# A change to a kernel

A Trainium2 kernel in raw Bass. Each change is traced through the code before it is run; then its result is given, and at the end why.

## The inputs

From the reference program:

~~~python
D_MODEL = 1024
BATCH = 1
SEQ = 128
DEPTH = 2
DEC_BATCH = 1
DEC_SEQ = 512
PAST_LEN = 256
GRID_W = 64
MLA_HEADS = D_MODEL // 128
MLA_NOPE = 64
MLA_ROPE = 32
MLA_V = 64
MLA_Q_RANK = 384
MLA_KV_RANK = 256
ROPE_BASE = 10000.0
Q_BLOCK = 128
HG_HEADS = D_MODEL // 256
HG_DK = 64
HG_DV = 64
HG_CHUNK = 16
HG_Z_CLIP = 60.0
MASK_NEG = -1e30
RW_HEADS = D_MODEL // 256
RW_HD = 64
RW_W_RANK = 64
RW_A_RANK = 64
RW_G_RANK = 128
RW_GN_EPS = 64e-5
N_EXPERTS = 16
EXPERT_FF = 1024
EC_FACTOR = 2
MLA_WIDTH = MLA_HEADS * MLA_V
HG_KW = HG_HEADS * HG_DK
HG_WIDTH = HG_HEADS * HG_DV
RW_WIDTH = RW_HEADS * RW_HD
MIX_WIDTH = MLA_WIDTH + HG_WIDTH + RW_WIDTH
MLA_COLS = MLA_Q_RANK + MLA_KV_RANK + MLA_ROPE
HG_COLS = 3 * HG_KW + 2 * HG_WIDTH
RW_COLS = 3 * RW_WIDTH + 2 * RW_W_RANK + 2 * RW_A_RANK + RW_G_RANK
IN_COLS = MLA_COLS + HG_COLS + RW_COLS
DEEPNORM_ALPHA = (2 * DEPTH) ** 0.25
DEEPNORM_BETA = (8 * DEPTH) ** -0.25
LN_EPS = 1e-5
RMS_EPS = 1e-6
~~~

The reference program's inputs, by name, type and shape:

~~~text
x_prompt: float32 [1, 128, 1024]
x_sample: float32 [1, 512, 1024]
cache_ckv: float32 [1, 2, 256, 256]
cache_krope: float32 [1, 2, 256, 32]
state_hgrn: float32 [1, 2, 2, 4, 64, 64]
state_rwkv: float32 [1, 2, 2, 4, 64, 64]
c: float32 [1, 1024]
c_ctx: float32 [1024]
ada_w: float32 [2, 1024, 6144]
ada_b: float32 [2, 6144]
w_in: float32 [2, 1024, 3104]
mla_q_norm: float32 [2, 384]
mla_w_uq: float32 [2, 384, 768]
mla_kv_norm: float32 [2, 256]
mla_w_ukv: float32 [2, 256, 1024]
hg_lb_logits: float32 [2, 2, 256]
hg_norm: float32 [2, 256]
rw_mu: float32 [2, 2, 1152]
rw_w0: float32 [2, 2, 256]
rw_w2: float32 [2, 2, 64, 256]
rw_a0: float32 [2, 2, 256]
rw_a2: float32 [2, 2, 64, 256]
rw_g2: float32 [2, 128, 256]
rw_k_k: float32 [2, 256]
rw_k_a: float32 [2, 256]
rw_r_k: float32 [2, 256]
rw_gn_w: float32 [2, 256]
rw_gn_b: float32 [2, 256]
w_out: float32 [2, 1024, 1024]
ln_g: float32 [2, 2, 1024]
ln_b: float32 [2, 2, 1024]
router: float32 [2, 1024, 16]
ex_w1: float32 [2, 16, 1024, 1024]
ex_w3: float32 [2, 16, 1024, 1024]
ex_w2: float32 [2, 16, 1024, 1024]
~~~

## The kernel

This version passes the check below. Parts that the changes do not touch are left out, as marked.

~~~python
from contextlib import ExitStack
import numpy as np
import concourse.bass as bass
from concourse import mybir
F32 = mybir.dt.float32
U32 = mybir.dt.uint32
ALU = mybir.AluOpType
ACT = mybir.ActivationFunctionType
AX = mybir.AxisListType.X
P = 128
DEPTH, DM, NPR, NSM = 2, 1024, 128, 512
NTOK = NPR + NSM
TILES = NTOK // P
# ... lines 14 to 20 left out
HH, HD = 4, 64
HG0 = MLA_COLS
RW0 = HG0 + 5 * HH * HD
NRW = 9
NE, FF = 16, 1024
CAPS, CAPP = 2 * NSM // NE, 2 * NPR // NE
CAP = CAPS + CAPP
# ... lines 28 to 34 stand in the diff
SCALE = float(QK) ** -0.5
PAD = NTOK + 3
TOKC = MLA_COLS + HH * HD
HGT = 6
WRING = 6
def pad_at(n):
    return n + 1 + (n >= NPR)
def constants():
# ... lines 43 to 48 left out
        same = s // (2 * h) == t // (2 * h)
# ... lines 50 to 52 left out
    for dr in range(2):
# ... lines 54 to 67 left out
    blk = (s // C == t // C).astype(np.float32)
# ... lines 69 to 91 left out
    return {
        "ident": np.eye(P, dtype=np.float32), "rwl": rwl.reshape(P, -1), "hgf": hgf, "rwm": rwm.reshape(P, -1),
        "blk": blk, "rope": rope.reshape(P, -1), "rot": rot, "turned": turned, "reset": reset.reshape(P, -1), "iota": iota,
        "base": base,
    }
PC = {}
# ... lines 98 to 103 left out
def layout(i):
# ... lines 105 to 115 left out
    out = {
# ... lines 117 to 128 left out
        "prow": np.concatenate([f(n) for n in ("mla_kv_norm", "rw_gn_w", "rw_gn_b")], -1),
# ... lines 130 to 145 left out
    def __init__(self, eng, sem, at=0):
        self.eng, self.sem, self.n = eng, sem, at
    def add(self, ins):
        self.n += 1
        ins.then_inc(self.sem, 1)
        return self.n
    def join(self):
        self.eng.wait_ge(self.sem, self.n)
    def link(self, ins):
        self.add(ins)
        self.join()
def program(nc, d, o, depth=DEPTH):
    ctx = ExitStack()
    used = []
    with ctx:
# ... lines 161 to 167 left out
        ident = sb("ident_sb", [P, P])
        rwl = sb("rwl_sb", [P, 2, LVR * C])
        rwm = sb("rwm_sb", [P, 2, P])
        blk = sb("blk_sb", [P, P])
# ... lines 172 to 180 left out
        prow = sb("prow_sb", [P, 3, 256])
        eps = sb("eps_sb", [P, 3])
        arena = sb("arena", [P, ARENA])
        ps = ctx.enter_context(nc.psum_tensor("ps", [P, 8, 512], F32))
        mod_d = nc.dram_tensor("mod_d", (2, 6, KD, P), F32, kind="Internal").ap()
        h2_d = nc.dram_tensor("h2_d", (NTOK, DM), F32, kind="Internal").ap()
        def part(at, *shape, rows=P, dt=F32):
            n = int(np.prod(shape))
            v = arena[0:rows, at:at + n]
            if dt != F32:
                v = v.bitcast(dt)
            if len(shape) > 1:
                names = "abcdef"[:len(shape)]
                v = v.rearrange(f"p ({' '.join(names)}) -> p {' '.join(names)}", **dict(zip(names, shape)))
            return v, at + n
        hT, a0 = part(0, KD, NTOK)
        mixT = hT
        hgT, a1 = part(a0, HGT, NTOK)
        rwT, a2 = part(a1, NRW, PAD)
# ... lines 200 to 208 left out
        S = {n: sem(n) for n in ("ld_cond", "st_y")}
        S.update({n: ctx.enter_context(nc.semaphore(n)) for n in ("ld_const", "ld_x0", "ld_x1") + EXPERT_WEIGHT_SEMS + MODULATION_WEIGHT_SEMS})
        e = Shared()
        e.nc, e.d, e.o, e.x, e.ident = nc, d, o, x, ident
        e.rwl = rwl[:, :, :].rearrange("p a (j n) -> p a j n", j=LVR)
        e.rwm, e.blk, e.rope, e.rot, e.reset = rwm, blk, rope, rot, reset
        e.scT, e.lball, e.lb, e.oml, e.modc, e.pcol = scT, lball, lb, oml, modc, pcol
        e.prow, e.eps, e.ps, e.mod_d, e.h2_d, e.part = prow, eps, ps, mod_d, h2_d, part
        e.hT, e.mixT, e.hgT, e.rwT, e.tok, e.gT, e.a0 = hT, mixT, hgT, rwT, tok, gT, a0
        e.a1, e.a2, e.FREE, e.chains, e.count, e.chain = a1, a2, FREE, chains, count, chain
        e.done = done
        e.S, e.mod_l = S, 0
        with nc.Block() as block:
# ... lines 222 to 225 left out
            def _(sp):
# ... lines 227 to 230 left out
                for dst, src in ((ident, "ident"), (blk, "blk"), (rot, "rot")):
                    sp.dma_start(dst[:, :], d[src]).then_inc(S["ld_const"], 16)
# ... lines 233 to 302 left out
RING = 5
# ... lines 304 to 318 left out
def modulation_steps(e, loaded):
    nc, d, l, S, ps = e.nc, e.d, e.mod_l, e.S, e.ps
    slots, brow, mrow, mt = modulation_memory(e)
    def sync(sp):
# ... lines 323 to 330 left out
        sp.dma_start(e.prow[:, :, :].rearrange("p a b -> p (a b)"),
                     d["prow"][l].rearrange("(o n) -> o n", o=1).to_broadcast([P, 3 * 256])).then_inc(S["ld_par"], 16)
# ... lines 333 to 338 left out
    def tensor(pe):
# ... lines 340 to 353 left out
        nc.tensor.transpose(ps[:, 6, 0:96], mt, e.ident[0:96, 0:96]).then_inc(S["modt"], 1)
    def rows(dve, s):
# ... lines 356 to 369 left out
def phase_modulation(e):
    e.mod_l = e.l
    sync, tensor, rows, columns = modulation_steps(e, RING)
# ... lines 373 to 391 left out
def phase_project(e):
    nc, d, l, S, ps = e.nc, e.d, e.l, e.S, e.ps
# ... lines 394 to 401 left out
    with nc.Block() as block:
# ... lines 403 to 436 left out
        def place(n):
            kind, a, b = groups[n]
            if kind == "T":
                c0, c1 = (NPR, NTOK) if b else (0, NPR)
                if a < HGT:
                    dst = e.hgT[:, a, c0:c1]
                elif a < HGT + NRW:
                    dst = e.rwT[:, a - HGT, pad_at(c0):pad_at(c0) + c1 - c0]
                else:
                    dst = e.gT[:, a - HGT - NRW, c0:c1]
            else:
                c0, c1 = spans[b]
                dst = e.tok[:, a, c0:c1]
            return dst, ps[:, n % 8, 0:c1 - c0]
        @block.scalar
        def _(act):
            for n in range(0, len(groups), 2):
                act.wait_ge(S["pj_ps"], n + 1)
                kind, a, b = groups[n]
                if kind == "x":
                    g = 1 if a else 0
                    for k in range(4):
                        kk = 4 * b + k
                        i = nc.scalar.activation(e.hT[:, kk, a * P:(a + 1) * P], ps[:, n % 8, k * P:(k + 1) * P], ACT.Identity,
                                                 bias=e.modc[:, g, 0, kk:kk + 1], scale=e.modc[:, g, 1, kk:kk + 1])
                else:
                    dst, src = place(n)
# ... lines 464 to 466 left out
        def _(dve):
# ... lines 468 to 470 left out
            for n in range(1, len(groups), 2):
# ... lines 472 to 479 left out
                else:
                    dst, src = place(n)
# ... lines 482 to 489 left out
def phase_attention(e):
    nc, d, o, l, S, ps, tok = e.nc, e.d, e.o, e.l, e.S, e.ps, e.tok
# ... lines 492 to 520 left out
    with nc.Block() as block:
        @block.sync
        def _(sp):
            e.clear_last(sp)
            for dst, src in ((uq, d["w_uq"][l]), (uk, d["w_uk"][l]), (uv, d["w_uv"][l]),
                             (cache[:, :, 0:KVR], d["c_ckv"][l].rearrange("(t p) n -> p t n", p=P)),
                             (cache[:, :, KVR:], d["c_kr"][l].rearrange("(t p) n -> p t n", p=P))):
                sp.dma_start(dst, src).then_inc(S["ld_mla"], 16)
# ... lines 529 to 554 left out
        def _(pe):
# ... lines 556 to 563 left out
            for t in range(KT):
# ... lines 565 to 573 left out
                nc.tensor.transpose(ps[0:ROPE, 2 * (t % 4) + 1, 2 * P:3 * P], src[:, KVR:KVR + ROPE],
                                    e.ident[:, :]).then_inc(S["tk_ps"], 1)
# ... lines 576 to 646 left out
        def _(act):
# ... lines 648 to 653 left out
            nc.scalar.activation(st[:, TILES:], st[:, TILES:], ACT.Sqrt, bias=e.eps[:, 0:1], scale=1.0 / KVR).then_inc(S["rms"], 1)
            for t in range(TILES):
                act.wait_ge(S["tq_ps"], t + 1)
                for k in range(3):
                    m = nc.scalar.activation(cqT[:, k, t * P:(t + 1) * P], ps[:, 2 * (t % 4), k * P:(k + 1) * P], ACT.Copy,
                                             scale=e.pcol[:, PC["qn"] + k:PC["qn"] + k + 1])
                m.then_inc(S["tq_ev"], 1)
            for t in range(KT):
                act.wait_ge(S["v_ps"], t + 1)
                nc.scalar.activation(V[:, t, :], ps[:, t % 4, :], ACT.Copy).then_inc(S["v_ev"], 1)
# ... lines 664 to 693 left out
            for t in range(TILES):
                act.wait_ge(S["mo_ps"], t + 1)
                nc.scalar.activation(e.mixT[:, 0:4, t * P:(t + 1) * P], ps[:, t % 4, :].rearrange("p (k n) -> p k n", k=4),
                                     ACT.Copy).then_inc(S["mo_ev"], 1)
            e.done("act", a)
        @block.gpsimd
        def _(pool):
# ... lines 701 to 704 left out
            mu = [e.pcol[:, PC[n]:PC[n] + NRW] for n in ("mu0", "mu1")]
# ... lines 706 to 718 left out
        def _(dve):
# ... lines 720 to 724 left out
            for t in range(TILES):
                nc.vector.scalar_tensor_tensor(tok[:, t, QR:QR + KVR], tok[:, t, QR:QR + KVR], st[:, TILES + t:TILES + t + 1],
                                               e.prow[:, 0, :], ALU.mult, ALU.mult).then_inc(S["kv_norm"], 1)
# ... lines 728 to 784 left out
def phase_hgrn(e):
    nc, d, o, l, S, ps, tok = e.nc, e.d, e.o, e.l, e.S, e.ps, e.tok
# ... lines 787 to 794 left out
    for _ in range(2):
# ... lines 796 to 809 left out
    sq = kT[:, 0:2, :].rearrange("p a n -> p (a n)").rearrange("p (t a n) -> p t a n", t=TILES, a=2)
    rs = kT[:, 2:4, :]
# ... lines 812 to 826 left out
        t, dr = units[u]
# ... lines 828 to 873 left out
    with nc.Block() as block:
# ... lines 875 to 889 left out
        def _(act):
            a = e.chain("act", act)
            for i, (c0, c1) in enumerate(parts):
# ... lines 893 to 895 left out
                nc.scalar.activation(f[:, :, c0:c1], f[:, :, c0:c1], ACT.Sigmoid).then_inc(S["hg_e"], 1)
# ... lines 897 to 913 left out
            nc.scalar.activation(sq, oT, ACT.Square).then_inc(S["hg_sq"], 1)
            for p in range(2):
                act.wait_ge(S["hg_ss"], p + 1)
                nc.scalar.activation(rs[:, p, :], ps[:, 2 * p:2 * p + 2, :].rearrange("p a b -> p (a b)")[:, 0:NTOK], ACT.Sqrt,
                                     bias=e.eps[:, 0:1], scale=1.0 / HD).then_inc(S["hg_rt"], 1)
# ... lines 919 to 939 left out
        def _(pe):
            def scores(u):
                t, dr = units[u]
                cols = slice(t * P, (t + 1) * P)
                def level(hp, j, dst):
                    keys = kT[:, 2 * dr + hp, cols] if j == 1 else KL[dr][:, j - 2, hp, :]
                    return nc.tensor.matmul(dst, keys, q_level(u, j - 1, hp), start=True, stop=True)
# ... lines 947 to 963 left out
            def out(u):
# ... lines 965 to 973 left out
                for hp in range(2):
# ... lines 975 to 979 left out
                    for j in range(LV + 1):
                        for b in range(2):
                            rows, h = slice(b * HD, (b + 1) * HD), 2 * hp + b
                            vals = tok[:, t, vcol + h * HD:vcol + (h + 1) * HD]
                            if j == 0:
                                at = 2 * hp * 512 + b * 256
                                nc.tensor.matmul(whole[rows], vals, am[:, u % 2, at:at + P], start=t == 0, stop=False)
# ... lines 987 to 990 left out
                            m = nc.tensor.matmul(whole[rows].rearrange("p (n s h) -> p n s h", s=2, h=hf)[:, :, 1 - dr, :], vals,
# ... lines 992 to 994 left out
            for u, (t, dr) in enumerate(units):
                scores(u)
                if (t, dr) not in last:
                    if u:
                        pe.wait_ge(S["st_new"], u)
                    for a in range(2):
                        m = nc.tensor.transpose(ps[:, 7, a * P:(a + 1) * P], KR[dr][:, a, :], e.ident[:, :])
# ... lines 1002 to 1013 left out
            for p in range(2):
                nc.tensor.matmul(ps[:, 2 * p, :], e.blk[:, :], sq[:, 0:4, p, :], start=True, stop=True)
                nc.tensor.matmul(ps[:, 2 * p + 1, 0:P], e.blk[:, :], sq[:, 4, p, :], start=True, stop=True
                                 ).then_inc(S["hg_ss"], 1)
        @block.vector
        def _(dve):
# ... lines 1020 to 1076 left out
            for u, (t, dr) in enumerate(units):
                for g in range(NG):
# ... lines 1079 to 1083 left out
                    nc.vector.tensor_tensor(am[:, u % 2, at].rearrange("p (b n) -> p b n", b=rep), src.rearrange("p (b n) -> p b n", b=rep),
                                            hgf[:, dr:dr + 1, m0:m1].to_broadcast([P, rep, m1 - m0]), ALU.mult
# ... lines 1086 to 1105 left out
                                                     oT[:, :, p, :], ALU.mult, ALU.mult))
            for p in range(2):
                dve.wait_ge(S["hg_rt"], p + 1)
                v.link(nc.vector.reciprocal(rs[:, p, :], rs[:, p, :]))
                nc.vector.tensor_tensor(e.mixT[:, 4 + p, :], og[:, p, :], rs[:, p, :], ALU.mult).then_inc(S["hg_on"], 1)
            e.done("dve", v)
RWKV_SEMS = (
# ... lines 1113 to 1119 stand in the diff
    nc, d, o, l, S, ps = e.nc, e.d, e.o, e.l, e.S, e.ps
    R = slice(0, NTOK)
    HI, LO = slice(C, P), slice(0, C)
    kk, z = e.part(e.a0, 2, NTOK)
    T, z = e.part(z, 3, NTOK)
    assert z <= e.a1
    F = e.rwT[:, :, 0:NTOK]
    KB, z = e.part(e.a2, 4, NCH, 2, C)
    AR, z = e.part(z, 4, 2, NTOK)
    Vc, z = e.part(z, NCH, HH * HD, rows=C)
    VU, z = e.part(z, 2, 8, HD)
    KBt, z = e.part(z, 2, 4, P)
    RH, z = e.part(z, HH, HD)
    Sm, z = e.part(z, 4, 2, HD)
    Sn, z = e.part(z, 4, 2, HD)
    S0, z = e.part(z, 4, HD)
    S0b, z = e.part(z, 4, 2, HD)
    Sfin, z = e.part(z, 4, 2, HD)
# ... lines 1138 to 1144 stand in the diff
    M, z1 = e.part(e.a0, 2, 8, P)
    So, z1 = e.part(z1, 4, P)
# ... lines 1147 to 1160 stand in the diff
    assert z <= ARENA, z
    cut = ((NPR, NTOK), (0, NPR))
    DECAY = -float(np.exp(-0.5))
    steps = [(0, 1), (1, 0)] + [(2 + i, NCH - 1 - i) for i in range(NCH - 2)]
    NS = len(steps)
    LVC = 5
    unit = e.rwl[:, :, 0:1, :].to_broadcast([P, 2, HH, C])
# ... lines 1168 to 1171 left out
    def blockrow(c):
        return slice(C * (c % 2), C * (c % 2) + C)
# ... lines 1174 to 1177 left out
    def ck(c):
        return slice(C * c, C * c + C)
# ... lines 1180 to 1182 left out
    ksq = lambda p: AR[:, 2 + p, 1, R]
    with nc.Block() as block:
        @block.sync
        def _(sp):
# ... lines 1187 to 1191 left out
            sp.dma_start(g2, d["w_g2"][l]).then_inc(S["ld_rw"], 16)
            sp.dma_start(S0, d["s_rw"][l].rearrange("d a p v -> p (d a) v")).then_inc(S["ld_rw"], 16)
            sp.wait_ge(S["rw_fin"], 1)
            for dr in range(2):
                for par in range(2):
                    sp.dma_start(o["n_rw"][0, l, dr].rearrange("(a b) v k -> b v a k", a=2)[par],
                                 So[par * HD:(par + 1) * HD, 2 * dr:2 * dr + 2, par * HD:(par + 1) * HD]).then_inc(S["st_rw"], 16)
            sp.wait_ge(S["st_rw"], 64)
        @block.scalar
        def _(act):
            a = e.chain("act", act)
            nc.scalar.activation(F[:, 6, R], F[:, 6, R], ACT.Tanh).then_inc(S["rw_th"], 1)
            for p in range(2):
                act.wait_ge(S["rw_k0"], p + 1)
                nc.scalar.activation(ksq(p), kk[:, p, R], ACT.Square).then_inc(S["rw_ksq"], 1)
            for n, (w, dr, pair, i) in enumerate(lora):
                if n == 4:
                    for p in range(2):
                        act.wait_ge(S["rw_kmax"], p + 1)
                        nc.scalar.activation(ksq(p), ksq(p), ACT.Sqrt).then_inc(S["rw_krt"], 1)
                act.wait_ge(S["lo_ps"], n + 1)
                c0, c1 = cut[i]
# ... lines 1214 to 1229 stand in the diff
            def factors(t):
                act.wait_ge(S["pr_ps"], 4 * t + 4)
                for par in range(2):
                    nc.scalar.activation(raw[:, t, :, 2 * par:2 * par + 2, :], product(par, 1), ACT.Copy).then_inc(S["m_ev"], 1)
            factors(0)
            factors(1)
            for n in range(LVC * TILES):
# ... lines 1237 to 1239 left out
                nc.scalar.activation(T1[:, n % 2], eight(4 + n % 2), ACT.Copy).then_inc(S["t1_sb"], 1)
                if n + 2 < TILES:
                    factors(n + 2)
            for s in range(-1, NS):
                if s >= 0:
                    for dr in range(2):
                        act.wait_ge(S["u_ps"], 2 * s + 2)
                        nc.scalar.activation(VU[HI, s % 2, 4 * dr:4 * dr + 4], ps[HI, 5 + dr, 0:4 * HD].rearrange("p (a b) -> p a b", a=4),
                                             ACT.Copy, scale=-1.0).then_inc(S["u_sb"], 1)
                if s + 1 < NS:
                    act.wait_ge(S["kb_ps"], s + 2)
                    nc.scalar.activation(KBt[:, (s + 1) % 2], ps[:, 4, :].rearrange("p (a b) -> p a b", a=4), ACT.Copy
                                         ).then_inc(S["kb_sb"], 1)
            act.wait_ge(S["fin_ps"], 1)
            nc.scalar.activation(So.rearrange("p a b -> p (a b)"), ps[:, 6, :], ACT.Copy).then_inc(S["rw_fin"], 1)
# ... lines 1255 to 1261 stand in the diff
                                     ACT.Copy).then_inc(S["ro_ev"], 1)
            e.done("act", a)
        @block.gpsimd
        def _(pool):
            c = e.chain("pool", pool)
            for dp in range(4):
# ... lines 1268 to 1271 left out
                c.link(nc.gpsimd.tensor_scalar(by_chunk(T[:, 1, R]), KB[:, dp, :, 1, :], col("ka", p), oka[:, p:p + 1], ALU.mult, ALU.add))
                c.link(nc.gpsimd.tensor_tensor(KB[:, dp, :, 0, :], by_chunk(T[:, 1, R]), by_chunk(F[:, 2 + p, R]), ALU.mult))
                if dp == 0:
                    pool.wait_ge(S["lo_ev"], len(lora))
                if dr == 0:
                    m = nc.gpsimd.tensor_copy(by_chunk(F[:, 6 + p, R]), KB[:, dp, :, 0, :])
                else:
                    m = nc.gpsimd.tensor_tensor(by_chunk(F[:, 6 + p, R]), by_chunk(F[:, 6 + p, R]), KB[:, dp, :, 0, :], ALU.add)
                m.then_inc(S["rw_kd"], 1)
                pool.wait_ge(S["rw_kd"], dp + 1)
            for p in range(2):
                c.link(nc.gpsimd.tensor_tensor(F[:, 6 + p, R], F[:, 6 + p, R], F[:, p, R], ALU.mult))
                nc.gpsimd.tensor_scalar(F[:, 6 + p, R], F[:, 6 + p, R], col("rk", p), None, ALU.mult).then_inc(S["rw_bon"], 1)
            pool.wait_ge(S["rw_pre"], 4)
            pool.wait_ge(S["rw_bon"], 2)
            for n in range(LVC * TILES):
                j, t = divmod(n, TILES)
                if j == 0:
                    pool.wait_ge(S["m_ev"], 2 * t + 2)
                if n >= 4:
                    pool.wait_ge(S["t1_ps"], 2 * (n - 4) + 2)
                nc.gpsimd.tensor_tensor(Mj[:, n % 4], raw[:, t], e.rwl[:, :, j + 2:j + 3, :].to_broadcast([P, 2, HH, C]), ALU.mult
                                        ).then_inc(S["mj"], 1)
# ... lines 1295 to 1301 stand in the diff
                for dr in range(2):
                    c.add(nc.gpsimd.tensor_copy(VU[LO, s % 2, 4 * dr:4 * dr + 4, :],
# ... lines 1304 to 1314 stand in the diff
            pe.wait_ge(S["rw_th"], 1)
            for p in range(2):
                pe.wait_ge(S["rw_ksq"], p + 1)
                for i, (c0, c1) in enumerate(cut):
                    nc.tensor.matmul(ps[:, 4 + 2 * p + i, 0:c1 - c0], e.blk[:, :], ksq(p)[:, c0:c1], start=True, stop=True
                                     ).then_inc(S["kn_ps"], 1)
            pe.wait_ge(S["ld_rw"], 64)
            for n, (w, dr, pair, i) in enumerate(lora):
                if n == 4:
                    pe.wait_ge(S["rw_kmax"], 2)
                if n >= 8:
                    pe.wait_ge(S["lo_ev"], n - 7)
                c0, c1 = cut[i]
# ... lines 1328 to 1343 stand in the diff
                    pe.wait_ge(S["l_ev"], t)
                for w in range(2):
                    for dp in range(4):
                        for cpar, rows in enumerate((LO, HI)):
                            c = 2 * t + cpar
                            for par, r in enumerate((LO, HI)):
                                keys, reads = KB[r, dp, c, 1, :], AR[r, dp, 0, ck(c)]
                                m = nc.tensor.matmul(ps[rows, (2 if w else 6) + par, dp * C:(dp + 1) * C], keys if w else reads,
# ... lines 1352 to 1354 left out
            def inner(n):
# ... lines 1356 to 1363 left out
                for u in range(2 * HH):
                    ln, h = divmod(u, HH)
                    for r in (LO, HI):
# ... lines 1367 to 1370 left out
            def outer(n):
# ... lines 1372 to 1375 left out
                if j < LVC - 1:
                    if n:
                        pe.wait_ge(S["xu"], n)
                    for u in range(2 * HH):
                        ln, h = divmod(u, HH)
                        for r in (LO, HI):
# ... lines 1382 to 1387 left out
                for u in range(2 * HH):
                    ln, h = divmod(u, HH)
                    for r in (LO, HI):
# ... lines 1391 to 1404 left out
            def matrices(s):
                chunks = steps[s]
# ... lines 1407 to 1409 left out
                for dp in range(4):
                    c = chunks[dp // 2]
                    for par, r in enumerate((LO, HI)):
                        m = nc.tensor.matmul(ps[:, par, dp * P:(dp + 1) * P], KB[r, dp, c].rearrange("p a b -> p (a b)"),
                                             AR[r, dp, :, ck(c)], start=True, stop=True)
                        if dp == 3:
                            m.then_inc(S["m_ps"], 1)
                for dp in range(4):
                    m = nc.tensor.transpose(ps[:, 4, dp * P:(dp + 1) * P], KB[:, dp, chunks[dp // 2]].rearrange("p a b -> p (a b)"),
                                            e.ident[:, :])
                m.then_inc(S["kb_ps"], 1)
            def with_state(b, chunks, w, s, sem):
                for pair in range(2):
                    both = [(dr, 2 * dr + pair, c, ps[blockrow(c), b, pair * P:(pair + 1) * P]) for dr, c in enumerate(chunks)]
                    for dr, dp, c, dst in both:
                        nc.tensor.matmul(dst, AR[:, dp, w, ck(c)], Sm[:, dp].rearrange("p a b -> p (a b)"), start=True, stop=False,
                                         skip_group_check=True)
                    for par in range(2):
                        for dr, dp, c, dst in both:
                            u = 2 * dp + par
                            m = nc.tensor.matmul(dst[:, par * HD:(par + 1) * HD], M[:, s % 2, u, w * C:(w + 1) * C], VU[:, s % 2, u, :],
# ... lines 1431 to 1434 left out
            for s, chunks in enumerate(steps):
                pe.wait_ge(S["sm"], s + 1)
                pe.wait_ge(S["vz"], s + 1)
                pe.wait_ge(S["m_sb"], 4 * s + 4)
                with_state(2, chunks, 0, s, S["rh_ps"])
                pe.wait_ge(S["rh_sb"], s + 1)
                if s:
                    pe.wait_ge(S["y_ev"], s)
                for h in range(HH):
                    for dr, c in enumerate(chunks):
                        m = nc.tensor.matmul(ps[HI, 5 + dr, h * HD:(h + 1) * HD], Yst[blockrow(c), c // 2, dr, h % 2 * 2 + h // 2, :],
                                             RH[blockrow(c), h, :], start=True, stop=True)
                        if h == HH - 1:
                            m.then_inc(S["u_ps"], 1)
                if s + 1 < NS:
# ... lines 1450 to 1452 left out
                for dp in range(4):
                    m = nc.tensor.matmul(ps[:, 7, dp * P:(dp + 1) * P], KBt[:, s % 2, dp, :],
                                         VU[:, s % 2, 2 * dp:2 * dp + 2, :].rearrange("p a b -> p (a b)"), start=True, stop=True)
                m.then_inc(S["rs_ps"], 1)
                with_state(3, chunks, 1, s, S["y_ps"])
            pe.wait_ge(S["rw_sfin"], 1)
# ... lines 1459 to 1479 stand in the diff
            v = e.chain("dve", dve)
            for p in range(2):
                nc.vector.tensor_scalar(kk[:, p, R], F[:, 2 + p, R], col("kk", p), None, ALU.mult).then_inc(S["rw_k0"], 1)
            nc.vector.memset(wwa, 0.0).then_inc(S["rw_wz"], 1)
            nc.vector.tensor_scalar(oka, pc[:, PC["ka"]:PC["ka"] + 2], -1.0, 1.0, ALU.mult, ALU.add).then_inc(S["rw_oka"], 1)
            for p in range(2):
# ... lines 1486 to 1491 left out
            for p in range(2):
# ... lines 1493 to 1495 left out
                nc.vector.tensor_tensor(kk[:, p, R], kk[:, p, R], ksq(p), ALU.mult).then_inc(S["rw_kn"], 1)
            dve.wait_ge(S["rw_kn"], 2)
            for dp in range(4):
                dr, p = divmod(dp, 2)
                lw = AR[:, dp, 0, R]
# ... lines 1501 to 1504 left out
                a, b, c = e.reset[:, dr, R], lw, T[:, 0, R]
# ... lines 1506 to 1509 left out
                g = by_chunk(T[:, 0, R])
# ... lines 1511 to 1513 left out
                v.link(nc.vector.tensor_tensor(g, g, per(mid).to_broadcast([P, NCH, C]), ALU.subtract))
                nc.vector.tensor_tensor(lw, T[:, 0, R], lw, ALU.subtract).then_inc(S["rw_E"], 1)
                dve.wait_ge(S["rw_E"], dp + 1)
                dve.wait_ge(S["rw_kd"], dp + 1)
                v.link(nc.vector.tensor_tensor(KB[:, dp, :, 1, :], KB[:, dp, :, 1, :], by_chunk(kk[:, p, R]), ALU.mult))
                dve.wait_ge(S["rw_ex"], 3 * dp + 1)
                for w in range(2):
                    v.add(nc.vector.tensor_tensor(KB[:, dp, :, w, :], KB[:, dp, :, w, :], by_chunk(T[:, 2, R]), ALU.mult))
                dve.wait_ge(S["rw_ex"], 3 * dp + 2)
                v.add(nc.vector.tensor_tensor(AR[:, dp, 1, R], AR[:, dp, 1, R], F[:, p, R], ALU.mult))
                dve.wait_ge(S["rw_ex"], 3 * dp + 3)
                m = nc.vector.tensor_tensor(lw, lw, kk[:, p, R], ALU.mult)
# ... lines 1526 to 1528 left out
            for dst, src, rows in ((slice(0, 1), slice(1, 2), (0, 2)), (slice(2, NCH - 1), slice(3, NCH), (0, 2)),
                                   (slice(1, 2), slice(0, 1), (2, 4)), (slice(3, NCH), slice(2, NCH - 1), (2, 4))):
                q = slice(*rows)
                v.link(nc.vector.tensor_tensor(G[:, q, dst], G[:, q, dst], mid[:, q, src], ALU.add))
# ... lines 1533 to 1538 left out
            for par, r in enumerate((LO, HI)):
                v.add(nc.vector.tensor_copy(Gb[r, :, :, par:par + 1], G[r].rearrange("p a (c o) -> p a c o", o=1)))
                for dr, c in ((0, 2), (1, NCH - 1)):
                    v.add(nc.vector.tensor_tensor(S0b[r, 2 * dr:2 * dr + 2, par, :], S0[r, 2 * dr:2 * dr + 2, :],
                                                  mid[r, 2 * dr:2 * dr + 2, c:c + 1].to_broadcast([C, 2, HD]), ALU.mult))
            v.join()
            dve.sem_inc(S["sm"], 1)
            def pairs(t):
                dve.wait_ge(S["pr_ps"], 4 * t + 4)
                for par in range(2):
                    v.add(nc.vector.tensor_tensor(X[:, t, :, 2 * par:2 * par + 2, :], product(par, 0),
                                                  e.rwl[:, :, 7:8, :].to_broadcast([P, 2, 2, C]), ALU.mult))
# ... lines 1551 to 1553 left out
                nc.vector.tensor_tensor(Yst[:, t], raw[:, t], e.rwl[:, :, 1:2, :].to_broadcast([P, 2, HH, C]), ALU.mult
# ... lines 1555 to 1563 left out
            dve.wait_ge(S["rw_bon"], 2)
# ... lines 1565 to 1570 left out
            def mask(s):
                for par in range(2):
                    dve.wait_ge(S["m_ps"], 2 * s + 2)
                    Mv = M[:, s % 2].rearrange("p (d a b) c -> p d a b c", d=2, a=2)
                    for dr in range(2):
                        nc.vector.tensor_tensor(Mv[:, dr, :, par, :], ps[:, par, dr * 2 * P:(dr + 1) * 2 * P].rearrange("p (a c) -> p a c", a=2),
                                                e.rwm[:, dr:dr + 1, :].to_broadcast([P, 2, P]), ALU.mult).then_inc(S["m_sb"], 1)
            mask(0)
            for s, chunks in enumerate(steps):
                dve.wait_ge(S["rh_ps"], 2 * s + 2)
                nc.vector.tensor_copy(RH, ps[:, 2, 0:4 * HD].rearrange("p (a b) -> p a b", a=4)).then_inc(S["rh_sb"], 1)
                if s + 1 < NS:
# ... lines 1583 to 1587 left out
                for dr in range(2):
                    q = slice(2 * dr, 2 * dr + 2)
                    v.add(nc.vector.tensor_tensor(to[:, q], Sn[:, q], Gb[:, q, chunks[dr], :].rearrange("p a (b o) -> p a b o", o=1)
                                                  .to_broadcast([P, 2, 2, HD]), ALU.mult))
                v.join()
                if s == 1:
                    v.link(nc.vector.tensor_copy(Sm, S0b))
# ... lines 1595 to 1601 stand in the diff
                    else:
# ... lines 1603 to 1629 stand in the diff
    for g in range(2):
        sp.dma_start(brow[:, g, :], e.mod_d[g, 2 + 3 * which].rearrange("k p -> (k p)").rearrange("(o n) -> o n", o=1)
                     .to_broadcast([P, DM])).then_inc(sem, 16)
def load_norm_rows(e, sp, which, gb, sem):
    d, l = e.d, e.l
    for i, name in enumerate(("ln_g", "ln_b")):
        sp.dma_start(gb[:, i, :], d[name][l, which].rearrange("(o n) -> o n", o=1).to_broadcast([P, DM])).then_inc(sem, 16)
def norm_steps(e, pre, src, brow, gb, y, st, src_ready, src_sem):
    nc, S, x = e.nc, e.S, e.x
# ... lines 1639 to 1663 left out
    def scalar(act):
        for t in range(TILES):
            act.wait_ge(S[pre + "var"], t + 1)
            nc.scalar.activation(st[:, t, 14:15], st[:, t, 13:14], ACT.Sqrt, bias=e.eps[:, 1:2]).then_inc(S[pre + "sd"], 1)
            act.wait_ge(S[pre + "nm"], t + 1)
            nc.scalar.activation(x[:, t, :], y[:, t % 2, :], ACT.Identity, bias=st[:, t, 15:16], scale=st[:, t, 14:15]
# ... lines 1670 to 1681 left out
    nc, d, l, S, ps = e.nc, e.d, e.l, e.S, e.ps
# ... lines 1683 to 1736 left out
def expert_memory(e):
# ... lines 1738 to 1740 left out
    r["xe"], z = e.part(z, 2, DM, rows=CAP)
# ... lines 1742 to 1752 left out
    r["iu"], z = e.part(z, NE, rows=CAP, dt=U32)
    r["iota"], z = e.part(z, NTOK)
    r["brow"], z = e.part(z, 2, DM)
    first = ARENA - 12 * 2048
# ... lines 1757 to 1765 left out
def norm2_rows(e):
    return e.part(ARENA - 8 * 2048, 2, DM)[0]
# ... lines 1768 to 1776 left out
def phase_route(e):
    nc, d, l, S, ps = e.nc, e.d, e.l, e.S, e.ps
# ... lines 1779 to 1784 left out
    aT, z = e.part(z, NTOK, rows=NE)
    val, z = e.part(z, CAP, rows=NE)
    pos, z = e.part(z, CAP, rows=NE, dt=U32)
    pf, z = e.part(z, CAP, rows=NE)
    base, z = e.part(z, CAP, rows=NE)
    assert z <= mem["kept"]
    NG = 2 * TILES
    with nc.Block() as block:
# ... lines 1793 to 1805 left out
        def _(pe):
            for n in range(NG):
# ... lines 1808 to 1810 left out
                for k in range(4):
                    kk = 4 * b + k
                    m = nc.tensor.transpose(ps[:, n % 8, k * P:(k + 1) * P], e.x[:, t, kk * P:(kk + 1) * P], e.ident[:, :])
# ... lines 1814 to 1823 left out
            for t in range(TILES):
                m = nc.tensor.transpose(ps[0:NE, 1 + t // 4, (t % 4) * P:(t % 4 + 1) * P], lg[:, t, :], e.ident[:, :])
# ... lines 1826 to 1828 left out
            nc.tensor.transpose(ps[0:CAP, 3, NE:2 * NE], val, e.ident[0:NE, 0:NE]).then_inc(S["ti_ps"], 1)
        @block.scalar
        def _(act):
            for n in range(0, NG, 2):
# ... lines 1833 to 1835 left out
                for k in range(4):
                    kk = 4 * b + k
                    m = nc.scalar.activation(hT[:, kk, t * P:(t + 1) * P], ps[:, n % 8, k * P:(k + 1) * P], ACT.Identity,
                                             bias=e.modc[:, g, 3, kk:kk + 1], scale=e.modc[:, g, 4, kk:kk + 1])
# ... lines 1840 to 1892 left out
def phase_experts(e):
    nc, d, l, S, ps = e.nc, e.d, e.l, e.S, e.ps
# ... lines 1895 to 1899 left out
    rows = (hA, hB)
# ... lines 1901 to 1912 left out
    with nc.Block() as block:
# ... lines 1914 to 2016 left out
        def _(act):
            def results(x):
# ... lines 2019 to 2024 left out
                nc.scalar.activation(yC[b * 32:b * 32 + CAPP, :], yes[c0:c0 + CAPP, :], ACT.Copy).then_inc(S["yc_sb"], 1)
                nc.scalar.activation(yP[p0:p0 + CAPS, :], yes[p0:p0 + CAPS, :], ACT.Copy).then_inc(S["ye_sb"], 1)
# ... lines 2027 to 2060 left out
            def add(i, k):
                t, h = blocks[k]
                dve.wait_ge(S["sp_ps"], NB * i + k + 1)
                half = slice(h * 512, (h + 1) * 512)
                if i:
                    m = nc.vector.tensor_tensor(yacc[:, t, half], yacc[:, t, half], ps[:, 6 + h, :], ALU.add)
                else:
                    m = nc.vector.scalar_tensor_tensor(yacc[:, t, half], e.x[:, t, half], ALPHA, ps[:, 6 + h, :], ALU.mult, ALU.add)
                m.then_inc(S["sc_ev"], 1)
# ... lines 2070 to 2103 left out
def phase_norm2(e):
    nc, S, x = e.nc, e.S, e.x
# ... lines 2106 to 2109 left out
    sync, tensor, rows, columns = modulation_steps(e, RING) if more else (None,) * 4
    with nc.Block() as block:
        @block.sync
        def _(sp):
# ... lines 2114 to 2117 left out
            else:
                for t in range(TILES):
# ... lines 2120 to 2123 left out
                    dst = e.o["y_s"][0, (t - 1) * P:t * P, :] if t else e.o["y_p"][0]
                    sp.dma_start(dst, x[:, t, :]).then_inc(S["st_y"], 16)
# ... lines 2126 to 2159 left out
        def _(act):
            for t in range(TILES):
                act.wait_ge(S["n2var"], t + 1)
                nc.scalar.activation(st[:, t, 14:15], st[:, t, 13:14], ACT.Sqrt, bias=e.eps[:, 1:2]).then_inc(S["n2sd"], 1)
# ... lines 2164 to 2195 left out
~~~

## The check

Each version is built for the chip and then run in the instruction-level simulator with its race detector on. The run must end, and the outputs must be finite and agree with the reference within bounds. A version can fail by a data race, a semaphore race, a deadlock, NaN or inf, wrong values, a read of memory that it has not written, or a refusal by the build. The simulator fills memory that was never written with NaN and refuses most reads of bytes that still belong to an earlier tile. The race detector takes semaphore waits and drains, with what follows from them, as order. Queue order serves between TensorE's matmuls and transposes, except in the row-tile case below; on another engine it does not order a compute instruction's write after an earlier compute instruction's read, whatever the distance. It also counts as data races, when nothing orders them, two engines on one PSUM bank and 32-partition quadrant, reads included; two matmuls from different row tiles of one tiling mode into one bank and quadrant; and two Pool instructions in which different Q7 cores both read or both write the same 16 partitions, the cores being counted from each operand's start partition. A wait on an engine's compute instruction covers its earlier compute instructions. Most reads of SBUF or PSUM bytes last written under another tensor's name are refused, padding included.

## Change 1, to the kernel above

~~~diff
--- before.py
+++ after.py
@@ -28,7 +28,7 @@
 ORDER = (((0, CAPS, 0, 1), (CAPS, CAP, CAPS, 0)), ((0, CAPS, CAPP, 1), (CAPS, CAP, 0, 0)))
 C = 64
 NCH = NTOK // C
-ARENA = 42900
+ARENA = 43264
 LV = 7
 LVR = 8
 ALPHA = float((2 * DEPTH) ** 0.25)
@@ -1113,7 +1113,7 @@
     "ld_rw", "rw_wz", "rw_oka", "bo_ev", "bonus", "rw_th", "rw_k0", "rw_ksq", "lo_ps", "lo_ev", "vt_ps", "vt_ev", "kn_ps",
     "rw_kmax", "rw_krt", "rw_kn", "rw_kd", "rw_bon", "rw_E", "rw_ex", "rw_pre", "rw_G0", "rw_G", "m_ps", "pr_ps",
     "kb_ps", "kb_sb", "mj", "t1_ps", "t1_sb", "sm", "vz", "rh_ps", "rh_sb", "u_ps", "u_sb", "rs_ps", "y_ps", "y_ev",
-    "rw_sfin", "fin_ps", "rw_fin", "st_rw", "gn_c", "gn_sq", "gn_var", "gn_rt", "bo_ps", "ga_ps", "rw_out", "ro_ps",
+    "rw_sfin", "fin_ps", "rw_fin", "st_rw", "gn_c", "gn_sq", "gn_var", "gn_rt", "bo_ps", "ga_ps", "ga_ev", "rw_sg", "rw_out", "ro_ps",
     "ro_ev", "dxy_ps", "m_ev", "l_ev", "dx_ps", "xu", "m_sb", "x0", "y0m", "y0", "xy",
 )
 def phase_rwkv(e):
@@ -1138,7 +1138,7 @@
     yst0 = z
     Yst, z = e.part(z, TILES, 2, HH, C)
     Mj, z = e.part(z, 4, 2, HH, C)
-    sq, _ = e.part(yst0, NCH * HH * HD, rows=C)
+    sq, _ = e.part(yst0, TILES * HH * HD)
     raw, z1 = e.part(e.a0, TILES, 2, HH, C)
     T1, z1 = e.part(z1, 2, 2, HH, C)
     assert z1 <= e.a1
@@ -1147,14 +1147,17 @@
     assert z1 <= e.a1
     X, z1 = e.part(e.a1, TILES, 2, HH, C)
     assert z1 <= e.a1 + 4 * PAD
-    ys, z1 = e.part(e.a1, NCH, HH * HD, rows=C)
+    ys, z1 = e.part(e.a1, TILES, HH * HD)
     assert z1 <= e.a1 + 4 * PAD
     mid, z = e.part(z, 4, NCH)
     end, z = e.part(z, 4, NCH)
     G, z = e.part(z, 4, NCH)
     Gb, z = e.part(z, 4, NCH, 2)
-    mu, z = e.part(z, NCH * HH, rows=C)
-    rs, z = e.part(z, NCH * HH, rows=C)
+    mu, z = e.part(z, TILES * HH)
+    rs, z = e.part(z, TILES * HH)
+    bon, z = e.part(z, TILES * HH)
+    Vp, z = e.part(z, TILES, HH * HD)
+    Wg, z = e.part(z, TILES, HH * HD)
     wwa, z = e.part(z, 2, 2, HH * HD)
     oka, z = e.part(z, 2)
     g2, z = e.part(z, HH * HD)
@@ -1214,16 +1217,22 @@
                 dst = by_chunk(AR[:, 2 * dr + pair, 0, c0:c1]) if w == 0 else KB[:, 2 * dr + pair, c0 // C:c1 // C, 1, :]
                 nc.scalar.activation(dst, by_chunk(ps[:, n % 8, 0:c1 - c0]), ACT.Sigmoid, bias=col("a0" if w else "w0", 2 * dr + pair)
                                      ).then_inc(S["lo_ev"], 1)
-            a.add(nc.scalar.activation(F[:, 8, R], F[:, 8, R], ACT.Sigmoid))
+            nc.scalar.activation(F[:, 8, R], F[:, 8, R], ACT.Sigmoid).then_inc(S["rw_sg"], 1)
+            for n in range(TILES):
+                act.wait_ge(S["vt_ps"], n + 1)
+                nc.scalar.activation(Vc[:, 2 * n:2 * n + 2, :], ps[LO, 2 * (n % 2), :].rearrange("p (a b) -> p a b", a=2), ACT.Copy
+                                     ).then_inc(S["vt_ev"], 1)
+                nc.scalar.activation(Vp[:, n, :], ps[:, 2 * (n % 2) + 1, 0:256], ACT.Copy).then_inc(S["vt_ev"], 1)
+            act.wait_ge(S["ga_ps"], 1)
+            nc.scalar.activation(Wg.rearrange("p t v -> p (t v)"), ps[:, 4:7, :].rearrange("p a b -> p (a b)")[:, 0:TILES * HH * HD], ACT.Copy
+                                 ).then_inc(S["ga_ev"], 1)
+            act.wait_ge(S["bo_ps"], 1)
+            nc.scalar.activation(bon, ps[:, 7, 0:TILES * HH], ACT.Copy).then_inc(S["bo_ev"], 1)
             for dp in range(4):
                 act.wait_ge(S["rw_E"], dp + 1)
                 nc.scalar.activation(T[:, 2, R], T[:, 0, R], ACT.Exp, scale=-1.0).then_inc(S["rw_ex"], 1)
                 nc.scalar.activation(AR[:, dp, 1, R], T[:, 0, R], ACT.Exp).then_inc(S["rw_ex"], 1)
                 nc.scalar.activation(AR[:, dp, 0, R], AR[:, dp, 0, R], ACT.Exp).then_inc(S["rw_ex"], 1)
-            for n in range(NCH // 2):
-                act.wait_ge(S["vt_ps"], n + 1)
-                nc.scalar.activation(Vc[:, 2 * n:2 * n + 2, :], ps[LO, 2 * (n % 2), :].rearrange("p (a b) -> p a b", a=2), ACT.Copy
-                                     ).then_inc(S["vt_ev"], 1)
             act.wait_ge(S["rw_G0"], 1)
             a.link(nc.scalar.activation(G, G, ACT.Exp))
             nc.scalar.activation(mid, mid, ACT.Exp).then_inc(S["rw_G"], 1)
@@ -1255,7 +1264,7 @@
             act.wait_ge(S["gn_c"], 1)
             nc.scalar.activation(sq, ys.rearrange("p a b -> p (a b)"), ACT.Square).then_inc(S["gn_sq"], 1)
             act.wait_ge(S["gn_var"], 1)
-            nc.scalar.activation(rs, rs, ACT.Sqrt, bias=e.eps[LO, 2:3], scale=1.0 / HD).then_inc(S["gn_rt"], 1)
+            nc.scalar.activation(rs, rs, ACT.Sqrt, bias=e.eps[:, 2:3], scale=1.0 / HD).then_inc(S["gn_rt"], 1)
             for k in range(2):
                 act.wait_ge(S["ro_ps"], k + 1)
                 nc.scalar.activation(e.mixT[:, 6 + k, :], ps[:, 2 * k:2 * k + 2, :].rearrange("p a b -> p (a b)")[:, 0:NTOK],
@@ -1295,7 +1304,7 @@
                 if j == 0:
                     pool.wait_ge(S["y0m"], t + 1)
                     nc.gpsimd.tensor_tensor(Yst[:, t], Yst[:, t], unit, ALU.add).then_inc(S["y0"], 1)
-            pool.wait_ge(S["vt_ev"], NCH // 2)
+            pool.wait_ge(S["vt_ev"], 2 * TILES)
             for s, chunks in enumerate(steps):
                 if s >= 2:
                     pool.wait_ge(S["y_ps"], 2 * (s - 1))
@@ -1304,11 +1313,14 @@
                                                 Vc[:, chunks[dr], :].rearrange("p (a v) -> p a v", a=4)))
                 c.join()
                 nc.gpsimd.memset(VU[HI, s % 2], 0.0).then_inc(S["vz"], 1)
-            Vv = Vc.rearrange("p c (h v) -> p (c h) v", v=HD)
-            pool.wait_ge(S["bo_ev"], 1)
-            pool.wait_ge(S["vz"], NS)
-            c.link(nc.gpsimd.tensor_tensor(Vv, Vv, mu.rearrange("p (n o) -> p n o", o=1).to_broadcast([C, NCH * HH, HD]), ALU.mult))
-            nc.gpsimd.tensor_tensor(Vc, Vc, e.prow[LO, 2:3, :].to_broadcast([C, NCH, HH * HD]), ALU.add).then_inc(S["bonus"], 1)
+                if s == 3:
+                    pool.wait_ge(S["bo_ev"], 1)
+                    pool.wait_ge(S["ga_ev"], 1)
+                    Vv = Vp.rearrange("p t (h v) -> p (t h) v", v=HD)
+                    c.link(nc.gpsimd.tensor_tensor(Vv, Vv, bon.rearrange("p (n o) -> p n o", o=1).to_broadcast([P, TILES * HH, HD]), ALU.mult))
+                    c.link(nc.gpsimd.tensor_tensor(Vp, Vp, e.prow[:, 2:3, :].to_broadcast([P, TILES, HH * HD]), ALU.add))
+                    c.link(nc.gpsimd.tensor_tensor(Vp, Vp, Wg, ALU.mult))
+                    nc.gpsimd.tensor_tensor(Wg, Wg, e.prow[:, 1:2, :].to_broadcast([P, TILES, HH * HD]), ALU.mult).then_inc(S["bonus"], 1)
             e.done("pool", c)
         @block.tensor
         def _(pe):
@@ -1328,16 +1340,30 @@
                 nc.tensor.matmul(ps[:, n % 8, 0:c1 - c0], wwa[:, dr, w, pair * P:(pair + 1) * P], F[:, 6 + w, c0:c1],
                                  start=True, stop=True).then_inc(S["lo_ps"], 1)
             pe.wait_ge(S["lo_ev"], len(lora))
-            for n in range(NCH // 2):
+            pe.wait_ge(S["rw_sg"], 1)
+            for t in range(TILES):
+                m = nc.tensor.matmul(ps[:, 4 + t // 2, (t % 2) * 256:(t % 2 + 1) * 256], F[:, 8, t * P:(t + 1) * P], g2, start=True, stop=True)
+            m.then_inc(S["ga_ps"], 1)
+            for n in range(TILES):
                 if n >= 2:
-                    pe.wait_ge(S["vt_ev"], n - 1)
+                    pe.wait_ge(S["vt_ev"], 2 * (n - 1))
                 for i in range(2):
                     for p in range(2):
-                        m = nc.tensor.transpose(ps[LO, 2 * (n % 2), i * 256 + p * P:i * 256 + (p + 1) * P], F[:, 4 + p, ck(2 * n + i)],
-                                                e.ident[:, :])
+                        nc.tensor.transpose(ps[LO, 2 * (n % 2), i * 256 + p * P:i * 256 + (p + 1) * P], F[:, 4 + p, ck(2 * n + i)],
+                                            e.ident[:, :])
+                for p in range(2):
+                    m = nc.tensor.transpose(ps[:, 2 * (n % 2) + 1, p * P:(p + 1) * P], F[:, 4 + p, n * P:(n + 1) * P], e.ident[:, :])
                 m.then_inc(S["vt_ps"], 1)
+            pe.wait_ge(S["rw_bon"], 2)
+            for t in range(TILES):
+                for p in range(2):
+                    m = nc.tensor.matmul(ps[:, 7, t * HH + 2 * p:t * HH + 2 * p + 2], F[:, 6 + p, t * P:(t + 1) * P], e.blk[:, 0:P:C],
+                                         start=True, stop=True)
+            m.then_inc(S["bo_ps"], 1)
             pe.wait_ge(S["rw_pre"], 4)
-            pe.wait_ge(S["vt_ev"], NCH // 2)
+            pe.wait_ge(S["vt_ev"], 2 * TILES)
+            pe.wait_ge(S["ga_ev"], 1)
+            pe.wait_ge(S["bo_ev"], 1)
             def products(t):
                 if t:
                     pe.wait_ge(S["m_ev"], 2 * t)
@@ -1459,21 +1485,10 @@
             for dp in range(4):
                 m = nc.tensor.transpose(ps[:, 6, dp * P:(dp + 1) * P], Sfin[:, dp].rearrange("p a b -> p (a b)"), e.ident[:, :])
             m.then_inc(S["fin_ps"], 1)
-            pe.wait_ge(S["rw_bon"], 2)
-            pe.wait_ge(S["y_ev"], NS)
-            for c in range(NCH):
-                for p in range(2):
-                    m = nc.tensor.matmul(ps[LO, 7, c * HH + 2 * p:c * HH + 2 * p + 2], F[:, 6 + p, ck(c)], e.blk[:, 0:P:C],
-                                         start=True, stop=True)
-            m.then_inc(S["bo_ps"], 1)
-            for c in range(NCH):
-                m = nc.tensor.matmul(ps[LO, c // 2, (c % 2) * 256:(c % 2 + 1) * 256], F[:, 8, ck(c)], g2, start=True, stop=True)
-            m.then_inc(S["ga_ps"], 1)
             pe.wait_ge(S["rw_out"], 1)
             for k in range(2):
-                for c in range(NCH):
-                    m = nc.tensor.transpose(ps[:, 2 * k + c // 8, (c % 8) * C:(c % 8 + 1) * C], ys[:, c, k * P:(k + 1) * P],
-                                            e.ident[LO, LO])
+                for t in range(TILES):
+                    m = nc.tensor.transpose(ps[:, 2 * k + t // 4, (t % 4) * P:(t % 4 + 1) * P], ys[:, t, k * P:(k + 1) * P], e.ident[:, :])
                 m.then_inc(S["ro_ps"], 1)
         @block.vector
         def _(dve):
@@ -1595,7 +1610,7 @@
                     dve.sem_inc(S["rw_sfin"], 1)
                 dve.sem_inc(S["sm"], 1)
                 for dr in range(2):
-                    dst = ys[:, chunks[dr], :]
+                    dst = ys[blockrow(chunks[dr]), chunks[dr] // 2, :]
                     src = ps[blockrow(chunks[dr]), 3, 0:4 * HD]
                     if first[s]:
                         v.add(nc.vector.tensor_copy(dst, src))
@@ -1603,27 +1618,21 @@
                         v.add(nc.vector.tensor_tensor(dst, dst, src, ALU.add))
                 v.join()
                 dve.sem_inc(S["y_ev"], 1)
-            yv = ys.rearrange("p c (h v) -> p (c h) v", v=HD)
-            col3 = lambda a: a.rearrange("p (n o) -> p n o", o=1).to_broadcast([C, NCH * HH, HD])
-            row3 = lambda i: e.prow[LO, i:i + 1, :].to_broadcast([C, NCH, HH * HD])
+            yv = ys.rearrange("p t (h v) -> p (t h) v", v=HD)
+            col3 = lambda a: a.rearrange("p (n o) -> p n o", o=1).to_broadcast([P, TILES * HH, HD])
             v.link(nc.vector.reduce_sum(mu, yv, AX))
             v.link(nc.vector.tensor_scalar(mu, mu, 1.0 / HD, None, ALU.mult))
             v.link(nc.vector.tensor_tensor(yv, yv, col3(mu), ALU.subtract))
             dve.sem_inc(S["gn_c"], 1)
-            dve.wait_ge(S["bo_ps"], 1)
-            nc.vector.tensor_copy(mu, ps[LO, 7, 0:NCH * HH]).then_inc(S["bo_ev"], 1)
             dve.wait_ge(S["gn_sq"], 1)
             v.link(nc.vector.reduce_sum(rs, sq.rearrange("p (n v) -> p n v", v=HD), AX))
             dve.sem_inc(S["gn_var"], 1)
+            dve.wait_ge(S["bonus"], 1)
+            v.link(nc.vector.tensor_tensor(ys, ys, Wg, ALU.mult))
             dve.wait_ge(S["gn_rt"], 1)
             v.link(nc.vector.reciprocal(rs, rs))
             v.link(nc.vector.tensor_tensor(yv, yv, col3(rs), ALU.mult))
-            v.link(nc.vector.tensor_tensor(ys, ys, row3(1), ALU.mult))
-            dve.wait_ge(S["bonus"], 1)
-            v.link(nc.vector.tensor_tensor(ys, ys, Vc, ALU.add))
-            dve.wait_ge(S["ga_ps"], 1)
-            v.link(nc.vector.tensor_tensor(ys.rearrange("p c v -> p (c v)"), ys.rearrange("p c v -> p (c v)"),
-                                           ps[LO, 0:5, :].rearrange("p a b -> p (a b)"), ALU.mult))
+            v.link(nc.vector.tensor_tensor(ys, ys, Vp, ALU.add))
             dve.sem_inc(S["rw_out"], 1)
             e.done("dve", v)
 def load_gate_rows(e, sp, which, brow, sem):
~~~

### Trace

1. Hunks in order.
- `ARENA` 42900 to 43264 words.
- New semaphores `ga_ev`, `rw_sg`.
- `sq` and `ys` become [128, 1280]; `mu`, `rs` become [128, 20]; new `bon`, `Vp`, `Wg`.
- ACT: the Sigmoid on `F[:, 8]` raises `rw_sg`; the `Vc` copies move ahead of the Exp loop, joined by copies into `Vp` (banks 1, 3), `Wg` (banks 4-6), `bon` (bank 7).
- ACT Sqrt takes `e.eps[:, 2:3]`.
- POOL waits `vt_ev` 10; the bonus block moves into `s == 3`, on `Vp` and `Wg`.
- PE: gate matmuls, extra transposes and bonus matmuls move before `products`; new waits on `rw_sg`, `rw_bon`, `ga_ev`, `bo_ev`.
- PE tail: bonus and gate matmuls go, with the waits on `rw_bon` and `y_ev` NS; output transposes run per tile.
- DVE: `dst` by `blockrow`; the tail uses `Wg`, `Vp`.

2. Space. The arena grows 364 words, 1456 bytes, to 173,056 bytes per partition. The other SBUF tensors are partly left out, so no total can be formed. Printed parts from `a2`: a0 = 5120, a1 = 8960, a2 = 8960 + 9·643 = 14747. KB, AR 5120 each, Vc 2560, VU 1024, KBt 1024, RH 256, four states 2048, S0 256 give 32155. Yst 2560 and Mj 2048 give 36763. mid, end, G, Gb 200 give 36963. mu, rs, bon 60, Vp and Wg 2560 give 39583. wwa 1024, oka 2, g2 256 give 40865, below 43264. All views are of one tensor, `arena`.

3. Gate matmuls: do banks 4-6 still have readers? t = 0..4 writes bank 4 halves, bank 5 halves, bank 6 columns 0:256. `lo_ev` at `len(lora)` closes the lora readers, and the `rw_kmax` wait closes the `kn_ps` readers. `rw_sg` covers the Sigmoid, `ld_rw` 64 covers `g2`. The `Wg` copy reads 512 + 512 + 256 = 1280 columns, all written. Each matmul has `start=True, stop=True`, so nothing accumulates.

4. `vt` ring. Two increments per n. n = 2 waits 2 (both copies of n = 0, banks 0 and 1), n = 3 waits 4, n = 4 waits 6 (n = 2, banks 0 and 1). The total is 10 = `2 * TILES` on PE and POOL. ACT reads banks 0-1 while PE writes banks 2-3, or the reverse. `Vp[:, n]` reads columns 0:256, written by p = 0, 1. The ring holds.

5. Can the new ACT order lock up? ACT now waits `bo_ps` before `for dp in range(4): act.wait_ge(S["rw_E"], dp + 1)`. The chain:
- `bo_ps` rises on PE after `pe.wait_ge(S["rw_bon"], 2)`.
- `rw_bon` rises on POOL after the whole dp loop, dp = 0..3.
- POOL's dp body needs `KB[:, dp, :, 1, :]` from lora, and waits `lo_ev` and its own `rw_kd`. It uses `T[:, 1]`; ACT's Exp uses `T[:, 0]` and `T[:, 2]`. No printed POOL line waits on `rw_ex` or `rw_E`.
- DVE waits `rw_kd` dp + 1 before scaling `KB[:, dp]`, so DVE follows POOL. Each dp has its own KB slice, and `T[:, 1]` is POOL's alone in print.
The waits at the head of POOL's dp body (lines 1268 to 1271) are left out. On the printed lines POOL reaches `rw_bon` 2 without the Exps, so PE raises `bo_ps`, ACT proceeds, DVE gets `rw_ex`, and PE's `rw_pre` 4 is met. No cycle is printed.

6. Bonus matmuls. Bank 7, columns 4t + 2p, 0..19, all 128 partitions; ACT copies 0:20 after `bo_ps`. During the `Wg` copy PE may write bank 7 while ACT reads 4-6: different banks. `products` writes banks 2, 3, 6, 7 behind the new waits `vt_ev` 10, `ga_ev` 1, `bo_ev` 1.

7. Who overwrites `F[:, 4:8]` and `F[:, 8]`? `X` lies at a1 within 4·PAD, rows 0-3 of `rwT`, and so does `ys` (1280 words). POOL overwrites `F[:, 6 + p]` after `lo_ev`, and the bonus matmuls read it after `rw_bon`. Rows 4, 5, 8 have no later printed writer in the phase.

8. POOL block at s = 3. `Vp` is covered by `vt_ev` 10, `bon` by `bo_ev`, `Wg` by `ga_ev`. All operands start at partition 0 with 128 partitions, so Q7 cores match. The third link reads `Wg` and joins before the write of `Wg`. `prow` is broadcast to all P partitions. `bonus` rises once. `Vc` is no longer modified, so steps 4..9 read it intact. All operands are SBUF.

9. `ys` in the step loop. steps = (0,1), (1,0), (2,9), (3,8) … (9,2). s = 0: `ys[LO, 0]` and `ys[HI, 0]` from the same rows of bank 3. s = 2: `ys[LO, 1]`, `ys[HI, 4]`. Chunks 0..9 fill every half of tiles 0..4, once by copy and once by add. Source and destination now start on the same partition. Tile t holds tokens 128t..128t+127, the layout of `Vp`, `Wg`, `bon`.

10. Values. Old: ((y − μ)·r·w + V·bon + b)·gate. New: `Wg` = gate·w, `Vp` = (V·bon + b)·gate, result (y − μ)·Wg·r + Vp. These are equal. `ys *= Wg` follows `dve.wait_ge(S["gn_sq"], 1)`, so the Square has read the centred `ys` first. `sq` now writes 128 partitions of `Yst`, whose last PE read (step 9, `u_ps`) precedes `y_ps`, `y_ev` and `gn_c`. Is `eps[HI, 2]` written? Its initialisation is left out; columns 0 and 1 are read on 128 partitions elsewhere, which does not decide column 2.

11. Removed waits. `y_ev` NS guarded banks 7 and 0-4 for the removed matmuls. The output transposes wait `rw_out`, which follows all DVE work. k = 0 writes bank 0 and bank 1 columns 0:128; k = 1 writes banks 2 and 3, 640 columns each as ACT reads. ACT's bank 4-6 reads lie elsewhere. The old gate matmul's ordering on the Sigmoid is now explicit. With `a.add` gone, the Sigmoid's completion is covered by ACT's later linked instructions.

12. Row tiles. The new matmuls and transposes all contract over 128 rows from partition 0. The `products` matmuls (K = 64) follow waits on ACT copies that themselves follow the earlier PE writes.

13. Weighing. No printed line shows a race, a cycle or an unwritten read. The riskiest new item is ACT's early wait on `bo_ps`, which is met because the printed POOL dp loop needs only `lo_ev` and `rw_kd`; the riskiest access is `products` reusing banks 6 and 7, closed by `pe.wait_ge(S["ga_ev"], 1)` and `pe.wait_ge(S["bo_ev"], 1)`. Open points lie in left-out lines: POOL's waits, `eps` and the SBUF total. The version is expected to pass.

Verdict before the run: it passes the check (chance of passing: 66 in 100).

### Result

The version failed with a data race.

~~~text
RaceCondition: Serialization hazard (Pool instruction with Q7 core 0 writing SBUF partitions 64-79 then Pool instruction with Q7 core 4 writing SBUF partitions 64-79): the earlier instruction is Pool instruction #371 and engine Pool is only synchronized with Pool instructions through #370 when the current instruction issues; two Q7 cores both reading, or both writing, the same 16 SBUF partitions at the same time can corrupt data and hang the Pool engine (seen on trn2 hardware). Make the Pool engine wait for the earlier instruction's completion before it issues the current one.
Earlier instruction:
I-5388 :  PL Memset wait:S[pool_chain]>=323 out=[dt.float32@arena_set+2796955:[[43264, 64], [1, 512]]] mode=Const constant=0  update:S[vz]++1
Current instruction:
I-5391 :  PL TensorTensor wait:S[ga_ev]>=1 out=[dt.float32@arena_set+37023:[[43264, 128], [1, 1280]]] in=[dt.float32@arena_set+37023:[[43264, 128], [1, 1280]], dt.float32@arena_set+37003:[[43264, 128], [1, 20], [0, 64]]] op=AluOpType.mult  update:S[pool_chain]++1
~~~

## Trying a fix

The message pairs two Pool writes of partitions 64-79. Earlier is #371, I-5388, the memset of `VU[HI, s % 2]`: its operand starts at partition 64, so core 0 writes 64-79. Its offset in the row, 2796955 - 64·43264 = 28059, is `VU` (27547) plus 512, so s is odd, here 3. Current is I-5391, the first link on `Vp` (37023) with `bon` (37003): it starts at partition 0, so core 4 writes 64-79. `c.join()` stands before the memset, which raises only `vz`; Pool is therefore synchronized through #370, and the waits on `bo_ev` and `ga_ev` concern ACT. The change moved the block into the loop and dropped the old `pool.wait_ge(S["vz"], NS)`. Step 8 compared only the block's own operands. Pool must wait for `vz` s + 1 before the first link. Afterwards, step 4's `c.join()` covers the last `Wg` write before its memset, so the other direction needs nothing.

~~~diff
--- before.py
+++ after.py
@@ -1315,4 +1315,5 @@
                 nc.gpsimd.memset(VU[HI, s % 2], 0.0).then_inc(S["vz"], 1)
                 if s == 3:
+                    pool.wait_ge(S["vz"], s + 1)
                     pool.wait_ge(S["bo_ev"], 1)
                     pool.wait_ge(S["ga_ev"], 1)
~~~

One memset per step makes `vz` 4 once the memset of s = 3 ends, so the wait covers #371 and can be met by Pool alone. Later `vz` increments are issued after the wait, so neither a cycle nor a semaphore race arises. No memory is added. What remains is a fault hidden behind this one: the initialisation of `eps` on the upper partitions is left out, as are lines on arena reuse. Both were open before and weigh moderately. Chance of passing: 82 in 100.

The patched version passed the check.

The run confirms that one wait on `vz` removes the reported race and that no second fault appears in the check; the patched version was not run on a chip. For the check it also closes the open points, although their lines are left out: a read of an unwritten part of `eps`, or of bytes refused in the arena, would have failed the run. The patch cures the fault and keeps the whole change. It gives up only the overlap of the fourth memset with the first multiply on `Vp`. No other printed place needs the same wait.

## Why change 1 failed

The rule comes from the check's description: Q7 cores are counted from each operand's start partition, and two cores may not write the same 16 partitions unordered, even at disjoint bytes. Before the change the block stood behind the wait for all memsets and wrote `Vc`, partitions 0-63 only. The message reports corruption and hangs on trn2; the Trainium skill, "GPSIMD Engine Reference", confirms that consecutive Pool instructions are no barrier.

The trace in hindsight. Step 8 went wrong: "All operands start at partition 0 with 128 partitions, so Q7 cores match." It looked at the block's own operands and their producers, and left out the Pool instruction directly above. The check's description and the printed lines sufficed to find it.

Step 11 listed removed waits for PE only and passed over the deleted `pool.wait_ge(S["vz"], NS)`, which step 1 also left unnamed. Step 13's "No printed line shows a race" is therefore false. The sums of step 2 hold: the message's offsets for `Vp` and `bon` follow from them. Step 5's reading that ACT's early wait on `bo_ps` closes no cycle also holds: the patched version keeps that order and passed.

To carry over. When a Pool block is moved or widened to 128 partitions, compare its operands' start partitions with those of every earlier Pool instruction that is not yet ordered before it, the one just before it first. Where different cores of the two would both write, or both read, the same 16 partitions, the check requires an order that covers the earlier instruction, such as a wait on its semaphore. List every wait that stood at the block's old place and find its counterpart at the new one.
